# A change to a kernel

A Trainium2 kernel in Tile for eight cores. Each change is traced through the code before it is run; then its result is given, and at the end why.

## The inputs

From the reference program:

~~~python
D_MODEL = 1024
BATCH = 1
SEQ = 512
DEPTH = 2
MLA_HEADS = 8
MLA_NOPE = 64
MLA_ROPE = 32
MLA_V = 64
Q_LORA = 256
KV_LORA = 256
DIFF_HEADS = 4
DIFF_D = 64
D_FF = 4 * D_MODEL
MLA_WIDTH = MLA_HEADS * MLA_V
DIFF_WIDTH = DIFF_HEADS * 2 * DIFF_D
D_MIX = MLA_WIDTH + DIFF_WIDTH
OFF_CQ = 0
OFF_CKV = OFF_CQ + Q_LORA
OFF_KR = OFF_CKV + KV_LORA
OFF_DQ = OFF_KR + MLA_ROPE
OFF_DK = OFF_DQ + DIFF_HEADS * 2 * DIFF_D
OFF_DV = OFF_DK + DIFF_HEADS * 2 * DIFF_D
P_IN = OFF_DV + DIFF_HEADS * 2 * DIFF_D
Q_BLOCK = 128
ROPE_THETA = 10000.0
EPS = 1e-6
SUBLN_EPS = 1e-5
kernel_name = "hybrid_mla_diffattn_alibi_encoder"
_drawn_inputs = setup_float32
def setup_float32(seed: int = 0) -> dict:
    key = jax.random.key(0)
    ks = jax.random.split(key, 18)
    f32 = jnp.float32
    L = DEPTH
    def w(k, shape, fan_in):
        return jax.random.normal(k, shape, f32) * (fan_in ** -0.5)
    def gain(k, shape):
        return 1.0 + 0.01 * jax.random.normal(k, shape, f32)
    return {
        "x": jax.random.normal(ks[0], (BATCH, SEQ, D_MODEL), f32),
        "w_in": w(ks[1], (L, D_MODEL, P_IN), D_MODEL),
        "g_mix": gain(ks[2], (L, D_MODEL)),
        "g_q": gain(ks[3], (L, Q_LORA)),
        "g_kv": gain(ks[4], (L, KV_LORA)),
        "w_uq": w(ks[5], (L, Q_LORA, MLA_HEADS * (MLA_NOPE + MLA_ROPE)), Q_LORA),
        "w_ukv": w(ks[6], (L, KV_LORA, MLA_HEADS * (MLA_NOPE + MLA_V)), KV_LORA),
        "lam_q1": 0.1 * jax.random.normal(ks[7], (L, DIFF_D), f32),
        "lam_k1": 0.1 * jax.random.normal(ks[8], (L, DIFF_D), f32),
        "lam_q2": 0.1 * jax.random.normal(ks[9], (L, DIFF_D), f32),
        "lam_k2": 0.1 * jax.random.normal(ks[10], (L, DIFF_D), f32),
        "g_sub": gain(ks[11], (L, 2 * DIFF_D)),
        "w_out": w(ks[12], (L, D_MIX, D_MODEL), D_MIX),
        "g_mlp": gain(ks[13], (L, D_MODEL)),
        "w_up": w(ks[14], (L, D_MODEL, D_FF), D_MODEL),
        "w_down": w(ks[15], (L, D_FF, D_MODEL), D_FF),
        "g_final": gain(ks[16], (D_MODEL,)),
    }
def setup_float32(seed=0):
    import zlib
    import numpy as np
    out = dict(_drawn_inputs(seed))
    spreads = {}
    factors = {'g_mix': 5.301,
     'g_q': 8.0,
     'g_kv': 8.0,
     'lam_q2': 4.606,
     'g_sub': 26.975,
     'g_mlp': 5.051,
     'g_final': 32.244}
    for name, (base, spread) in spreads.items():
        noise = np.random.default_rng([zlib.crc32(name.encode()), seed]).standard_normal(out[name].shape)
        drawn = base * np.exp(spread * noise) if base else spread * noise
        out[name] = __import__('jax').numpy.asarray(drawn.astype(out[name].dtype))
    for name, factor in factors.items():
        out[name] = (out[name] * factor).astype(out[name].dtype)
    return out
def setup_inputs():
    return {k: jnp.asarray(v).astype(jnp.bfloat16) for k, v in setup_float32(0).items()}
~~~

## The kernel

This version passes the check below. Parts that the changes do not touch are left out, as marked.

~~~python
import math
import ml_dtypes
import numpy as np
import concourse.bass as bass
from concourse import mybir
BF = mybir.dt.bfloat16
F16 = mybir.dt.float16
F32 = mybir.dt.float32
AF = mybir.ActivationFunctionType
ALU = mybir.AluOpType
AX = mybir.AxisListType
ET = mybir.EngineType
GROUPS = [list(range(8))]
ALL8 = ("core_a", "core_b", "hbm")
D, S, L = 1024, 512, 2
OFF_DQ, OFF_DK, OFF_DV = 544, 1056, 1568
EPS, SUBLN_EPS = 1e-6, 1e-5
QSCALE = 96.0**-0.5
HW = 256
CH = [(0, 256), (256, 128), (384, 128)]
US = 16.0
USF = 256.0
# ... lines 23 to 39 left out
class Ops:
    LAT = 190
    def __init__(self):
        self.ops = []
        self.boost = 0
    def add(self, eng, dur, fn, deps=(), alloc=None, frees=(), at=0, lat=None):
        alts = eng if isinstance(eng, dict) else {eng: dur}
        o = dict(
            alts=alts, fn=fn, deps=[d for d in deps if d is not None], alloc=alloc, frees=list(frees),
            at=at, lat=self.LAT if lat is None else lat, i=len(self.ops), boost=self.boost,
        )
        self.ops.append(o)
        return o
    def run(self, banks):
        ops = self.ops
# ... lines 55 to 58 left out
        free, left, live = {}, list(ops), dict(banks)
# ... lines 60 to 85 left out
        return sorted(ops, key=lambda o: (o["start"], o["i"]))
def kernel(tc, ins, outs):
    nc = tc.nc
    pid = nc.partition_id()
    head, half = pid // 2, pid % 2
# ... lines 91 to 95 left out
    d_strips = nc.inline_tensor(strips_np, name="c_strips")
# ... lines 97 to 106 left out
    ):
        def sb(name, shape, dt=BF, tag=None):
            return pool.tile(shape, dt, name=name, tag=tag or name)
        def ps(shape, dt=F32, tag="mm"):
            return psum.tile(shape, dt, name=tag, tag=tag, bufs={"mm": 6, "pa": 1, "pb": 1}[tag])
        def wk(name, shape, dt, bufs=2, tag=None):
            return work.tile(shape, dt, name=name, tag=tag or name, bufs=bufs)
        U = [
            sb(f"U{i}", [128, 4, 8, 128], F16, tag=None if i else "WU") for i in range(2 * L + 1)
        ]
        SG = [None] + [sb(f"SG{i}", [8, S], F32) for i in range(1, 2 * L + 1)]
        DD = [sb(f"DD{l}", [128, 8, 2, 128], F16) for l in range(L)]
        KA = [sb(f"KA{l}", [128, S], F16) for l in range(L)]
        OD = [sb(f"OD{l}", [128, 8, HW], F16) for l in range(L)]
        OM = [[sb(f"OM{l}_{o}", [128, 4, w], F16) for o, w in CH] for l in range(L)]
        R8 = [[sb(f"R8{l}_{o}", [128, 8, w], F16) for o, w in CH] for l in range(L)]
        shared = [t[:] for t in (*U[1:], *SG[1:], *DD, *KA, *OD, *sum(OM, []), *sum(R8, []))]
        def load(t, src, eng=None):
            (eng or nc.sync).dma_start(out=t, in_=src)
        def rows(ap):
            return ap.rearrange("(k p) f -> p k f", p=128)
        ident, ident16 = sb("ident", [128, 128]), sb("ident16", [128, 128], F16)
        ident32 = sb("ident32", [128, 128], F32)
        xt = sb("xt", [128, 4, D], tag="WDN")
        grow = sb("grow", [56, 128])
        WL, WD, UQ, UKV, WOM, WOD, WU, WDN = {}, {}, {}, {}, {}, {}, {}, {}
        def load_lora(l):
            wl = WL[l]
            load(wl[:, :, 0:256], rows(w_in[l, :, bass.ds(half * 256, 256)]))
            load(wl[:, :, 256:288], rows(w_in[l, :, 512:544]))
        def load_diff(l):
            wd = WD[l]
            load(wd[:, 1], rows(w_in[l, :, bass.ds(OFF_DK + head * 128, 128)]))
            load(wd[:, 0], rows(w_in[l, :, bass.ds(OFF_DQ + head * 128, 128)]))
            load(wd[:, 2], rows(w_in[l, :, bass.ds(OFF_DV + head * 128, 128)]))
        def load_mla(l):
            uq, ukv = sb(f"UQ{l}", [128, 2, 128]), sb(f"UKV{l}", [128, 2, 128])
            load(uq[:, :, 0:96], rows(ins["w_uq"][l, :, bass.ds(pid * 96, 96)]))
            load(ukv[:], rows(ins["w_ukv"][l, :, bass.ds(pid * 128, 128)]))
            UQ[l], UKV[l] = uq, ukv
        def rot_mla(l):
            uq = UQ[l]
            nc.gpsimd.tensor_scalar(uq[:, :, 96:112], uq[:, :, 80:96], -1.0, None, op0=ALU.mult)
            nc.gpsimd.tensor_copy(uq[:, :, 112:128], uq[:, :, 64:80])
        def load_out(l):
            wod, wom = sb(f"WOD{l}", [128, 4, 128], tag="WOD"), sb(f"WOM{l}", [128, 4, 128], tag="WOM")
            load(wod[:], rows(ins["w_out"][l, 512:1024, :]))
            for r in range(8):
                load(
                    wom[r * 16 : (r + 1) * 16, :, :],
                    ins["w_out"][l, r * 64 : (r + 1) * 64, :].rearrange("(t p) f -> p t f", p=16),
                )
            WOD[l], WOM[l] = wod, wom
        def load_mlp(l):
            for k in range(0, 8, 2):
                load(WU[l][:, k : k + 2, :], rows(ins["w_up"][l, k * 128 : (k + 2) * 128, :]))
            for k in range(4):
                load(WDN[l][:, k, :], ins["w_down"][l, k * 128 : (k + 1) * 128, :])
        def new_qkv(l):
            WL[l] = sb(f"WL{l}", [128, 8, 288], tag="WL")
            WD[l] = sb(f"WD{l}", [128, 3, 8, 128], tag="WD")
        def new_mlp(l):
            WU[l] = sb(f"WU{l}", [128, 8, 512], tag="WU")
            WDN[l] = sb(f"WDN{l}", [128, 4, D], tag="WDN")
        def mark(tiles, gate):
            for t in tiles:
                nc.gpsimd.tensor_copy(t, gate)
        def const(name, shape, v, dt=F32):
            t = sb(name, shape, dt)
            nc.gpsimd.memset(t[:], v)
            return t
        ones = sb("ones", [128, 256])
# ... lines 179 to 194 left out
        load_lora(0)
        load(WD[0][:, 1], rows(w_in[0, :, bass.ds(OFF_DK + head * 128, 128)]))
        load(ident16[:], d_ident16[:, :])
        load(ident32[:], d_ident32[:, :])
        cstok = sb("cstok", [128, 64], F32)
        load(cstok[:], d_cstok[bass.ds(head * 128, 128), :])
        load(WD[0][:, 0], rows(w_in[0, :, bass.ds(OFF_DQ + head * 128, 128)]))
        strip = sb("strip", [128, 640], F16)
        load(
            strip[:],
            d_strips[bass.ds(head, 1), :, bass.ds(256 - half * 256, 640)].rearrange(
                "a p f -> (a p) f"
            ),
        )
        load(WD[0][:, 2], rows(w_in[0, :, bass.ds(OFF_DV + head * 128, 128)]))
        lamv, sel = sb("lamv", [2 * L, 2, 64]), sb("sel", [2 * L, L], F32)
        for i, nm in enumerate(("lam_q1", "lam_k1", "lam_q2", "lam_k2")):
            load(lamv[(i // 2) * L : (i // 2 + 1) * L, i % 2, :], ins[nm][:, :], nc.gpsimd)
        load(sel[:], d_sel[:, :], nc.gpsimd)
        load(grow[16:32, :], ins["g_mlp"][:, :].rearrange("l (t p) -> (l t) p", p=128), nc.gpsimd)
        load(grow[32:40, :], ins["g_final"][:].rearrange("(t p) -> t p", p=128), nc.gpsimd)
        load(grow[40:42, :], ins["g_sub"][:, :], nc.gpsimd)
        load_mla(0)
# ... lines 218 to 220 left out
        DV = [sb(f"dv{l}", [128, 4, 128], F16, tag="dv") for l in range(L)]
        VT = [sb(f"vt{l}", [128, 4, 64], F16, tag="vt") for l in range(L)]
        DK = [sb(f"dk{l}", [128, S], F16, tag="dk") for l in range(L)]
        DQ = [sb(f"dq{l}", [128, HW], F16, tag="dq") for l in range(L)]
        QA = [sb(f"qa{l}", [128, S], F16, tag="qa") for l in range(L)]
        RB = [sb(f"rb{i % 2}_{i}", [128, S], F32, tag=f"rb{i % 2}") for i in range(2 * L)]
        RCOL = {i: sb(f"rcol{i}", [128, 4], F32) for i in range(0, 2 * L + 1, 2)}
        MS = {i: sb(f"ms{i}", [128, 4], F32) for i in range(0, 2 * L + 1, 2)}
# ... lines 229 to 234 left out
        gl = [sb(f"gl{l}", [128, 2], F32) for l in range(L)]
        gsub, gmlp_own, neglam, gout = (
            [sb(f"{n}{l}", [128, 1], F32) for l in range(L)] for n in ("gsub", "gmlpo", "neglam", "gout")
        )
        nsem = L * (2 + 6 * len(CH))
        with tc.collective(replica_groups=GROUPS, shared_outs=shared, sems=nsem) as cc:
            free_sems = list(cc.sems)
            ops = Ops()
            add = ops.add
            PE, ACT, DVE, POOL, SP, NET = "pe", "act", "dve", "pool", "sp", "net"
            def bcast(dst, src, sem=None, **kw):
                s = sem or free_sems.pop(0)
                inc = cc.remote_dma_broadcast_einops(dst, src, remote_sem=s, **kw)
                if sem is None:
                    cc.wait_inc(s, inc, acquire=[dst])
                return inc
            def either(n, sbuf16=False):
                return {ACT: 172 + 0.6 * n, DVE: (64 + 0.53 * n) if sbuf16 else (66 + 1.05 * n)}
            def copy_out(e, out, in_, scale=None):
                if e == ACT:
                    nc.scalar.activation(out, in_, AF.Copy, scale=1.0 if scale is None else scale)
                elif scale is None:
                    nc.vector.tensor_copy(out, in_)
                else:
                    nc.vector.tensor_scalar(out, in_, scale, None, op0=ALU.mult)
            def accumulate(out, pairs):
                n = len(pairs)
                for i, (a, b) in enumerate(pairs):
                    nc.tensor.matmul(out, a, b, start=(i == 0), stop=(i == n - 1))
            T = {}
            def toks(c):
                return slice(CH[c][0], CH[c][0] + CH[c][1])
            def blocks(c):
                return slice(CH[c][0] // 128, (CH[c][0] + CH[c][1]) // 128)
            bank_a, bank_b = ps([128, 4, 128], tag="pa"), ps([128, 2, 4, 64], tag="pb")
            idle = bank_b[:, 1].rearrange("p a b -> p (a b)")
            def po(u):
                return bank_a[:, u, :] if u < 4 else bank_b[:, 0, u - 4, :]
            def matmuls(key, shape, cols, pairs, deps, dt=F32, at=0):
                def fn(e):
                    T[key] = ps(shape, dt)
                    accumulate(T[key][:], pairs())
                return add(PE, cols * COLNS, fn, deps, alloc="mm", at=at)
            COLNS, FILL = 0.46, 0.6
            XAT = [2900, 3950, 4750, 5550]
            def gains_first(e):
                T["g"] = ps([128, 16], BF)
                nc.tensor.transpose(T["g"][:], grow[0:16, :], ident[0:16, 0:16])
            def gains_first_out(e):
                nc.vector.tensor_scalar(gmix[:], T["g"][:, 0:8], 1.0 / US, None, op0=ALU.mult)
# ... lines 285 to 300 left out
                def tr(e):
                    p = T["x", c, k] = ps([128, 2, 128], BF)
                    for t in range(2):
                        nc.tensor.transpose(
                            p[:, t, :],
                            xt[:, 2 * c + t, k * 128 : (k + 1) * 128],
                            ident[:],
                        )
                def ev(e):
                    copy_out(e, U[0][:, 2 * c : 2 * c + 2, k, :], T["x", c, k][:], gmix[:, k : k + 1])
# ... lines 311 to 314 left out
            UOK = {(0, c): xok[o // HW] for c, (o, w) in enumerate(CH)}
# ... lines 316 to 333 left out
                def ln(e):
                    T["lc", i, c] = wk("lc", [128, n], F32, bufs=3)
                    nc.scalar.activation(T["lc", i, c][:], MS[i][:, cs], AF.Ln)
                def ex(e):
                    nc.scalar.activation(
                        RCOL[i][:, cs], T["lc", i, c][:], AF.Exp, bias=ln_us[:], scale=-0.5
                    )
# ... lines 341 to 344 left out
            def rstd_rows(i, c, deps):
                w = CH[c][1]
                def ln(e):
                    T["lg", i, c] = wk("lg", [128, w], F32, bufs=3)
                    nc.scalar.activation(
                        T["lg", i, c][:], T["rr", i, c][:], AF.Ln, bias=eps_c[:], scale=1.0 / D
                    )
                def ex(e):
                    nc.scalar.activation(
                        RB[i][:, toks(c)], T["lg", i, c][:], AF.Exp, bias=lnus_c[:], scale=-0.5
                    )
                boost, ops.boost = ops.boost, 20000
                o = matmuls(
                    ("rr", i, c),
                    [128, w],
                    4 * w,
                    lambda: [(ones32[:], SG[i][:, toks(c)])],
                    deps,
                )
                o = add(ACT, 100 + 0.8 * w, ex, [add(ACT, 110 + 0.8 * w, ln, [o], frees=["mm"])])
                ops.boost = boost
                return o
# ... lines 367 to 376 left out
                def ev(e):
                    copy_out(e, RB[0][:, t * 128 : t * 128 + 128], T["sr", t][:])
# ... lines 379 to 388 left out
            RR = {(0, c): sr[blocks(c)] for c in range(len(CH))}
            RC = {(0, c): [CC0[o // HW]] for c, (o, w) in enumerate(CH)}
            H = [sb(f"H0_{c}", [128, w], F32) for c, (o, w) in enumerate(CH)]
            def own_slab(c):
                o, w = CH[c]
                def tr(e):
                    p = T["own", c] = ps([128, w], BF)
                    for t in range(w // 128):
                        nc.tensor.transpose(
                            p[:, t * 128 : (t + 1) * 128],
                            xt[:, o // 128 + t, bass.ds(pid * 128, 128)],
                            ident[:],
                        )
# ... lines 402 to 405 left out
            HOK = [own_slab(c) for c in range(len(CH))]
            def gains_rest(e):
                T["gr"] = ps([128, 42], BF)
                nc.tensor.transpose(T["gr"][:], grow[0:42, :], ident[0:42, 0:42])
# ... lines 410 to 413 left out
            GTL = add(DVE, 90, lambda e: nc.vector.tensor_copy(gTl[:], T["grl"][:]), [o], frees=["mm"])
            o = add(PE, 60, gains_rest, alloc="mm", at=9000)
            GT = add(DVE, 117, lambda e: nc.vector.tensor_copy(gT[:], T["gr"][:]), [o], frees=["mm"])
            GL = [
# ... lines 418 to 439 left out
            GOWN = add(POOL, 1100, own_gains, [GT], at=12000)
# ... lines 441 to 449 left out
            def lambdas_mm(e):
                T["lam"] = ps([128, L])
                nc.tensor.matmul(
                    T["lam"][:], lams[:].to_broadcast([2 * L, 128]), sel[:], start=True, stop=True
                )
            def lambdas(e):
                for l in range(L):
                    nc.vector.tensor_scalar(
                        neglam[l][:], T["lam"][:, l : l + 1], -lam_init[l], None, op0=ALU.add
                    )
            o = add(PE, 60, lambdas_mm, [o], alloc="mm")
            NLAM = add(DVE, 140, lambdas, [o], frees=["mm"])
            ROT = {0: add(POOL, 400, lambda e: rot_mla(0), at=15000)}
            def mixer_in(l, c, W):
                i, w = 2 * l, CH[c][1]
                dk = matmuls(
                    ("dk", l, c),
                    [128, w],
                    8 * w,
                    lambda: [(WD[l][:, 1, k, :], U[i][:, blocks(c), k, :]) for k in range(8)],
                    UOK[i, c] + [W],
                    at=10000 if l == 0 else 0,
                )
                DKOK[l, c] = add(
# ... lines 474 to 502 left out
            DKOK, DVOK, UPEND = {}, {}, {}
            def lora(l, W):
                ops.boost = 5000
                i = 2 * l
                both = sum((UOK[i, c] for c in range(len(CH))), [])
                cols = sum((RC[i, c] for c in range(len(CH))), [])
                mm = matmuls(
                    ("pl", l),
                    [128, 288],
                    8 * 288,
                    lambda: [
                        (
                            U[i][:, bass.ds(head, 1), k, :].rearrange("p a f -> p (a f)"),
                            WL[l][:, k, :],
                        )
                        for k in range(8)
                    ],
                    both + [W],
                    at=8300 if l == 0 else 0,
                )
                def own_stats(e):
                    T["ro"], T["me"] = wk("ro", [128, 1], F32), wk("me", [128, 1], F32)
                    nc.gpsimd.tensor_scalar(
                        T["me"][:], MS[i][:, bass.ds(head, 1)], EPS / US**2, None, op0=ALU.mult
                    )
                    nc.gpsimd.tensor_copy(T["ro"][:], RCOL[i][:, bass.ds(head, 1)])
                st = add(POOL, 300, own_stats, cols)
                def sumsq(e):
                    T["ss"], jk = wk("ss", [128, 3], F32), wk("jk", [128, 256], F32, bufs=1)
                    nc.scalar.activation(
                        jk[:], T["pl", l][:, 0:256], AF.Square, accum_out=T["ss"][:, 0:1]
                    )
                def ln(e):
                    nc.scalar.activation(
                        T["ss"][:, 1:2], T["ss"][:, 0:1], AF.Ln, bias=T["me"][:], scale=1.0 / 256
                    )
                def ex(e):
                    nc.scalar.activation(T["ss"][:, 2:3], T["ss"][:, 1:2], AF.Exp, scale=-0.5)
                s = add(ACT, 360, sumsq, [mm])
                s = add(ACT, 190, ln, [s, st])
                s = add(ACT, 95, ex, [s])
                def scaled(e):
                    T["cl"] = wk("cl", [128, 256], F16)
                    copy_out(e, T["cl"][:], T["pl", l][:, 0:256], T["ss"][:, 2:3])
                def rope_a(e):
                    T["kr"], T["ka"] = wk("kr", [128, 32], F32), wk("ka", [128, 32], F32)
                    nc.vector.tensor_scalar(T["kr"][:], T["pl", l][:, 256:288], T["ro"][:], None, op0=ALU.mult)
                def rope_b(e):
                    T["kb"] = kb = wk("kb", [128, 32], F32)
                    kr = T["kr"]
                    nc.gpsimd.tensor_tensor(T["ka"][:], kr[:], cstok[:, 0:32], op=ALU.mult)
                    nc.gpsimd.tensor_tensor(kb[:, 0:16], kr[:, 16:32], cstok[:, 32:48], op=ALU.mult)
                    nc.gpsimd.tensor_tensor(kb[:, 16:32], kr[:, 0:16], cstok[:, 48:64], op=ALU.mult)
                    T["krb"] = wk("krb", [128, 2, 32], F16)
                    for r in range(2):
                        nc.gpsimd.tensor_tensor(T["krb"][:, r], T["ka"][:], kb[:], op=ALU.add)
                cl = add({ACT: 330, DVE: 392}, 0, scaled, [s])
                kr = add(POOL, 700, rope_b, [add(DVE, 100, rope_a, [mm, st])])
                def tr(e):
                    p = T["lt", l] = ps([128, 3, 128], F16)
                    for t in range(2):
                        nc.tensor.transpose(p[:, t, :], T["cl"][:, t * 128 : (t + 1) * 128], ident16[:])
                def tr_k(e):
                    nc.tensor.transpose(
                        T["lt", l][0:64, 2, :], T["krb"][:].rearrange("p a f -> p (a f)"), ident16[:]
                    )
                def ls(e):
                    T["ls"] = wk("ls", [128, 2, 128], F16)
                    nc.vector.tensor_tensor(
                        T["ls"][:],
                        T["lt", l][:, 0:2, :],
                        gl[l][:].unsqueeze(2).to_broadcast([128, 2, 128]),
                        op=ALU.mult,
                    )
                def ks(e):
                    T["ks"] = wk("ks", [64, 64], F16)
                    copy_out(e, T["ks"][:], T["lt", l][0:64, 2, bass.ds(half * 64, 64)])
                t0 = add(PE, 130, tr, [cl], alloc="mm")
                t1 = add(PE, 70, tr_k, [kr, t0])
                e0 = add(DVE, 335, ls, [t0, GL[l]])
                e1 = add({ACT: 104, DVE: 98}, 0, ks, [t1], frees=["mm", "mm"])
                def send(e):
                    e2 = free_sems.pop(0)
                    inc = bcast(DD[l][:], T["ls"][:], sem=e2, repeat="R p t f -> S p R t f")
                    inc += bcast(KA[l][64:128, :], T["ks"][:], sem=e2, repeat="R p f -> S p (R f)")
                    cc.wait_inc(e2, inc, acquire=[DD[l][:], KA[l][64:128, :]])
                DDOK[l] = add(NET, 1700, send, [e0, e1])
                ops.boost = 0
                mq = matmuls(
                    ("dq", l),
                    [128, 2, 128],
                    8 * HW,
                    lambda: [
                        (
                            WD[l][:, 0, k, :],
                            U[i][:, bass.ds(half * 2, 2), k, :],
                        )
                        for k in range(8)
                    ],
                    both + [W],
                    at=11600 if l == 0 else 0,
                )
                DQOK[l] = add(
                    DVE,
                    335,
                    lambda e: nc.vector.scalar_tensor_tensor(
                        DQ[l][:],
                        T["dq", l][:].rearrange("p a f -> p (a f)"),
                        -0.125,
                        RB[i][:, bass.ds(half * HW, HW)],
                        op0=ALU.mult,
                        op1=ALU.mult,
                    ),
                    [mq] + sum((RR[i, c] for c in range(len(CH))), []),
                    frees=["mm"],
                )
            DDOK, DQOK = {}, {}
            def mla_in(l):
                dd = [DDOK[l], ROT[l]]
                q = matmuls(
                    ("mq", l),
                    [128, S],
                    2 * S,
                    lambda: [(UQ[l][:, k, :], DD[l][:, 0:8:2, k, :]) for k in range(2)],
                    dd,
                )
# ... lines 629 to 669 left out
            def attention(l):
                qok, vok = mla_in(l)
                dvok = sum((DVOK[l, c] for c in range(len(CH))), [])
                def scores(u):
                    p = T["s", u] = ps([128, S])
                    if u < 4:
                        t, m = u // 2, u % 2
                        r = slice(64 * m, 64 * m + 64)
                        nc.tensor.matmul(
                            p[:], DQ[l][r, t * 128 : (t + 1) * 128], DK[l][r, :], start=True, stop=True
                        )
                    else:
                        q = u - 4
                        nc.tensor.matmul(
                            p[:], QA[l][:, q * 128 : (q + 1) * 128], KA[l][:, :], start=True, stop=True
                        )
                def row_max(u):
                    nb = T["nb", u] = wk("nb", [128, 1], F32, bufs=4)
                    if u < 4:
                        t = u // 2
                        sc = T["sc", u] = wk("sc", [128, S], F32, bufs=4)
                        nc.vector.tensor_tensor_reduce(
                            sc[:],
                            T["s", u][:],
                            strip[:, 128 - 128 * t : 640 - 128 * t],
                            1.0,
                            3.0e38,
                            ALU.add,
                            ALU.min,
                            nb[:],
                        )
                    else:
                        nc.vector.tensor_reduce(nb[:], T["s", u][:], axis=AX.X, op=ALU.max, negate=True)
                def expo(u):
                    src, sign = (T["sc", u], -1.0) if u < 4 else (T["s", u], 1.0)
# ... lines 705 to 715 left out
                def probs(u, e):
                    T["pt", u] = wk("pt", [128, 4, 128], F16, bufs=4)
                    copy_out(e, T["pt", u][:], T["tp", u][:])
                def values(u):
                    V = DV[l] if u < 4 else VT[l]
                    accumulate(
                        po(u), [(T["pt", u][:, k, :], V[:, k, :]) for k in range(4)]
                    )
                X, V = {}, {}
                for u in range(8):
                    d = [DQOK[l]] + [DKOK[l, c] for c in range(len(CH))] if u < 4 else qok[(u - 4) // 2]
                    s = add(PE, S * COLNS + 10, lambda e, u=u: scores(u), d, alloc="mm")
                    m = add(DVE, 610, lambda e, u=u: row_max(u), [s], frees=["mm"] if u < 4 else [])
                    X[u] = add(
                        ACT, 670, lambda e, u=u: expo(u), [m], frees=["mm"] if u >= 4 else []
                    )
                    t = add(PE, 270, lambda e, u=u: transposes(u), [X[u]], alloc="mm")
                    p = add(
                        either(S, True), 0, lambda e, u=u: probs(u, e), [t], frees=["mm"]
                    )
                    V[u] = add(
# ... lines 737 to 741 left out
                def ratio_a(t, e):
                    T["rs", t] = wk("rs", [128, 3], F32)
                    nc.vector.reciprocal(T["rs", t][:, 0:1], T["mm", 2 * t + 1][:])
                def ratio_b(t, e):
                    r, s0 = T["rs", t], T["mm", 2 * t]
                    nc.gpsimd.tensor_scalar(
                        r[:, 1:2], r[:, 0:1], neglam[l][:], s0[:], op0=ALU.mult, op1=ALU.mult
                    )
                    nc.gpsimd.tensor_scalar(
                        r[:, 2:3], s0[:], s0[:], SUBLN_EPS, op0=ALU.mult, op1=ALU.mult
                    )
                def map0(t, e):
                    T["od", t] = wk("od", [128, 128], F32)
                    copy_out(e, T["od", t][:], po(2 * t))
                def combine(t, e):
                    nc.vector.scalar_tensor_tensor(
                        T["od", t][:],
                        po(2 * t + 1),
                        T["rs", t][:, 1:2],
                        T["od", t][:],
                        op0=ALU.mult,
                        op1=ALU.add,
                    )
                def sumsq(t, e):
                    T["s1", t], oj = wk("s1", [128, 3], F32), wk("oj", [128, 128], F32)
                    nc.scalar.activation(
                        oj[:], T["od", t][:], AF.Square, accum_out=T["s1", t][:, 0:1]
                    )
                def ln(t, e):
                    s = T["s1", t]
                    nc.scalar.activation(
                        s[:, 1:2], s[:, 0:1], AF.Ln, bias=T["rs", t][:, 2:3], scale=1.0 / 128
                    )
                def ex(t, e):
                    s = T["s1", t]
                    nc.scalar.activation(s[:, 2:3], s[:, 1:2], AF.Exp, scale=-0.5)
                def normed(t, e):
                    T["on", t] = wk("on", [128, 128], F16)
                    if e == POOL:
                        nc.gpsimd.tensor_scalar(
                            T["on", t][:], T["od", t][:], T["s1", t][:, 2:3], None, op0=ALU.mult
                        )
                    else:
                        copy_out(e, T["on", t][:], T["od", t][:], T["s1", t][:, 2:3])
                def back(t, e):
                    if t == 0:
                        T["ot"] = ps([128, HW], F16)
                    nc.tensor.transpose(T["ot"][:, t * 128 : (t + 1) * 128], T["on", t][:], ident16[:])
                def gained(e):
                    T["odt"] = wk("odt", [128, HW], F16)
                    copy_out(e, T["odt"][:], T["ot"][:], gsub[l][:])
                ops.boost = 3000
                prev = None
                for t in range(2):
                    ra = add(DVE, 75, lambda e, t=t: ratio_a(t, e), [X[2 * t + 1]])
                    rb = add(POOL, 560, lambda e, t=t: ratio_b(t, e), [ra, NLAM])
                    m0 = add(either(128), 0, lambda e, t=t: map0(t, e), [V[2 * t]])
                    cb = add(
                        DVE, 263, lambda e, t=t: combine(t, e), [V[2 * t + 1], m0, rb]
                    )
                    o = add(ACT, 300, lambda e, t=t: sumsq(t, e), [cb])
                    o = add(ACT, 190, lambda e, t=t: ln(t, e), [o])
                    o = add(ACT, 95, lambda e, t=t: ex(t, e), [o])
                    o = add({ACT: 260, DVE: 200, POOL: 480}, 0, lambda e, t=t: normed(t, e), [o])
                    prev = add(
                        PE, 70, lambda e, t=t: back(t, e), [o, prev], alloc=None if t else "mm"
                    )
                o = add({ACT: 330, DVE: 200}, 0, gained, [prev, GOWN], frees=["mm"])
                ODOK[l] = add(
                    NET, 1456, lambda e: bcast(OD[l][:], T["odt"][:], repeat="R p f -> S p R f"), [o],
                )
                def rsum(u, e):
                    T["rm", u] = wk("rm", [128, 1], F32, bufs=4)
                    nc.vector.reciprocal(T["rm", u][:], T["mm", u][:])
                def onorm(u, e):
                    T["om", u] = wk("om", [128, 64], F16, bufs=4)
                    copy_out(e, T["om", u][:], po(u), T["rm", u][:])
                def oback(c, i, e):
                    if i == 0:
                        T["omp", c] = ps([64, CH[c][1]], F16)
                    u = 4 + blocks(c).start + i
                    nc.tensor.transpose(
# ... lines 824 to 851 left out
            ODOK, OMOK = {}, {}
            ROW = {}
            def publish(i, c, src, deps, gain, frees):
                w = CH[c][1]
                def gained(e):
                    T["hg", i, c] = wk("hg", [128, w], F32, bufs=4)
                    nc.gpsimd.tensor_scalar(T["hg", i, c][:], H[c][:], gain[:], None, op0=ALU.mult)
# ... lines 859 to 891 left out
                sok = add(
                    NET,
                    30,
                    lambda e: bcast(
                        SG[i][:, toks(c)], T["row", i, c][:], repeat="R p f -> S (R p) f"
                    ),
                    [s],
                )
                UOK[i, c] = [uok]
                return sok
            def out_proj(l, c):
                i = 2 * l + 1
                ops.boost = (3000, 1500, 0)[c]
                o_, w = CH[c]
                q = slice(o_ % HW, o_ % HW + w)
                def od(e):
                    p = T["op", l, c] = ps([128, w])
                    for h in range(4):
                        nc.tensor.matmul(
                            p[:], WOD[l][:, h, :], OD[l][:, 2 * h + o_ // HW, q], start=(h == 0), stop=False
                        )
                def om(e):
                    p = T["op", l, c]
                    for t in range(4):
                        nc.tensor.matmul(
                            p[:], WOM[l][:, t, :], OM[l][c][:, t, :], start=False, stop=(t == 3)
                        )
                o = add(PE, 8 * w * COLNS, lambda e: (od(e), om(e)), [ODOK[l], OMOK[l, c]], alloc="mm")
                sok = publish(i, c, ("op", l, c), [o], gmlp_own[l], ["mm"])
                RR[i, c] = [rstd_rows(i, c, [sok])]
            def mlp(l, c, W):
                i = 2 * l + 1
                acts, w = [], CH[c][1]
                ops.boost = (15000, 7500, 0)[c]
                def relu(m, e):
                    T["re", c, m] = wk("relu", [128, w], F16, bufs=3)
                    nc.vector.scalar_tensor_tensor(
                        T["re", c, m][:], T["up", l, c, m][:], 0.0, RB[i][:, toks(c)], op0=ALU.max, op1=ALU.mult
                    )
                def sq(m, e):
# ... lines 932 to 1008 left out
                def tr(g, e):
                    p = T["fp", t, g] = ps([128, 4, 128], F16)
                    for k in range(4):
                        nc.tensor.transpose(
                            p[:, k, :],
                            uf[:, t, 4 * g + k, :],
                            ident16[:],
                        )
# ... lines 1017 to 1038 left out
            W = None
            for l in range(L):
# ... lines 1041 to 1045 left out
                def fetch_mlp(e, l=l):
                    new_mlp(l)
                    g = DD[l][0:1, 7, 1, 124:128]
                    mark(
                        [
# ... lines 1051 to 1054 left out
                    )
                    load_mlp(l)
                ops.boost = 0
                used = [DDOK[l], DQOK[l]] + HOK
                for c in range(len(CH)):
                    used += UOK[2 * l, c] + DVOK[l, c] + [DKOK[l, c]]
                W = add(POOL, 250, fetch_mlp, used)
                for c in range(len(CH)):
                    out_proj(l, c)
                ops.boost = 0
                if l + 1 < L:
                    def fetch_next(e, l=l):
                        new_qkv(l + 1)
                        wd, wl = WD[l + 1], WL[l + 1]
                        g = RB[2 * l + 1][0:1, S - 4 : S]
                        mark([wd[0:1, 0:3, 0, 0:1].rearrange("p a b -> p (a b)")], g[:, 0:3])
                        mark([wl[0:1, 0, 254:258]], g)
                        load_diff(l + 1)
                        load_lora(l + 1)
                        load_mla(l + 1)
                        load_out(l + 1)
                    WN = add(POOL, 250, fetch_next, UOK[2 * l + 1, 2] + RR[2 * l + 1, 2])
                    ROT[l + 1] = add(POOL, 400, lambda e, l=l: rot_mla(l + 1), [WN], at=0)
                for c in range(len(CH)):
                    sok = mlp(l, c, W)
                    j = 2 * l + 2
                    if l + 1 < L:
                        RC[j, c] = [rstd_cols(j, c, [sok])]
                        RR[j, c] = [rstd_rows(j, c, [sok])]
                    else:
                        RC[j, c] = [rstd_cols(j, c, [sok], ln_us=lnusf_c)]
                if l + 1 < L:
                    W = WN
# ... lines 1088 to 1103 left out
~~~

## The check

Each version is built for the chip and then run in the instruction-level simulator with its race detector on. The run must end, and the outputs must be finite and agree with the reference within bounds. A version can fail by a data race, a semaphore race, a deadlock, NaN or inf, wrong values, a read of memory that it has not written, or a refusal by the build. The simulator fills memory that was never written with NaN and refuses most reads of bytes that still belong to an earlier tile. Tile gives a tile its slot at its first write; tiles of one tag take their slots in the order in which the code first writes them, while other ready work may be reordered; a deadlock over slots is found when the kernel is built.

## Change 1, to the kernel above

~~~diff
--- before.py
+++ after.py
@@ -117,10 +117,10 @@
         SG = [None] + [sb(f"SG{i}", [8, S], F32) for i in range(1, 2 * L + 1)]
         DD = [sb(f"DD{l}", [128, 8, 2, 128], F16) for l in range(L)]
         KA = [sb(f"KA{l}", [128, S], F16) for l in range(L)]
-        OD = [sb(f"OD{l}", [128, 8, HW], F16) for l in range(L)]
+        OD = [[sb(f"OD{l}_{t}", [128, 8, 128], F16) for t in range(2)] for l in range(L)]
         OM = [[sb(f"OM{l}_{o}", [128, 4, w], F16) for o, w in CH] for l in range(L)]
         R8 = [[sb(f"R8{l}_{o}", [128, 8, w], F16) for o, w in CH] for l in range(L)]
-        shared = [t[:] for t in (*U[1:], *SG[1:], *DD, *KA, *OD, *sum(OM, []), *sum(R8, []))]
+        shared = [t[:] for t in (*U[1:], *SG[1:], *DD, *KA, *sum(OD, []), *sum(OM, []), *sum(R8, []))]
         def load(t, src, eng=None):
             (eng or nc.sync).dma_start(out=t, in_=src)
         def rows(ap):
@@ -134,6 +134,10 @@
             wl = WL[l]
             load(wl[:, :, 0:256], rows(w_in[l, :, bass.ds(half * 256, 256)]))
             load(wl[:, :, 256:288], rows(w_in[l, :, 512:544]))
+        def swap_lora(l):
+            wl = WL[l]
+            nc.gpsimd.tensor_copy(wl[:, :, 288:304], wl[:, :, 272:288])
+            nc.gpsimd.tensor_copy(wl[:, :, 304:320], wl[:, :, 256:272])
         def load_diff(l):
             wd = WD[l]
             load(wd[:, 1], rows(w_in[l, :, bass.ds(OFF_DK + head * 128, 128)]))
@@ -163,7 +167,7 @@
             for k in range(4):
                 load(WDN[l][:, k, :], ins["w_down"][l, k * 128 : (k + 1) * 128, :])
         def new_qkv(l):
-            WL[l] = sb(f"WL{l}", [128, 8, 288], tag="WL")
+            WL[l] = sb(f"WL{l}", [128, 8, 320], tag="WL")
             WD[l] = sb(f"WD{l}", [128, 3, 8, 128], tag="WD")
         def new_mlp(l):
             WU[l] = sb(f"WU{l}", [128, 8, 512], tag="WU")
@@ -199,10 +203,10 @@
         cstok = sb("cstok", [128, 64], F32)
         load(cstok[:], d_cstok[bass.ds(head * 128, 128), :])
         load(WD[0][:, 0], rows(w_in[0, :, bass.ds(OFF_DQ + head * 128, 128)]))
-        strip = sb("strip", [128, 640], F16)
+        strip = sb("strip", [128, 768], F16)
         load(
             strip[:],
-            d_strips[bass.ds(head, 1), :, bass.ds(256 - half * 256, 640)].rearrange(
+            d_strips[bass.ds(head, 1), :, bass.ds(128 - half * 128, 768)].rearrange(
                 "a p f -> (a p) f"
             ),
         )
@@ -236,7 +240,7 @@
         gsub, gmlp_own, neglam, gout = (
             [sb(f"{n}{l}", [128, 1], F32) for l in range(L)] for n in ("gsub", "gmlpo", "neglam", "gout")
         )
-        nsem = L * (2 + 6 * len(CH))
+        nsem = L * (3 + 6 * len(CH))
         with tc.collective(replica_groups=GROUPS, shared_outs=shared, sems=nsem) as cc:
             free_sems = list(cc.sems)
             ops = Ops()
@@ -459,6 +463,7 @@
                     )
             o = add(PE, 60, lambdas_mm, [o], alloc="mm")
             NLAM = add(DVE, 140, lambdas, [o], frees=["mm"])
+            SWAP = {0: add(POOL, 500, lambda e: swap_lora(0), at=7600)}
             ROT = {0: add(POOL, 400, lambda e: rot_mla(0), at=15000)}
             def mixer_in(l, c, W):
                 i, w = 2 * l, CH[c][1]
@@ -508,8 +513,8 @@
                 cols = sum((RC[i, c] for c in range(len(CH))), [])
                 mm = matmuls(
                     ("pl", l),
-                    [128, 288],
-                    8 * 288,
+                    [128, 320],
+                    8 * 320,
                     lambda: [
                         (
                             U[i][:, bass.ds(head, 1), k, :].rearrange("p a f -> p (a f)"),
@@ -517,7 +522,7 @@
                         )
                         for k in range(8)
                     ],
-                    both + [W],
+                    both + [W, SWAP[l]],
                     at=8300 if l == 0 else 0,
                 )
                 def own_stats(e):
@@ -544,27 +549,33 @@
                 def scaled(e):
                     T["cl"] = wk("cl", [128, 256], F16)
                     copy_out(e, T["cl"][:], T["pl", l][:, 0:256], T["ss"][:, 2:3])
-                def rope_a(e):
-                    T["kr"], T["ka"] = wk("kr", [128, 32], F32), wk("ka", [128, 32], F32)
-                    nc.vector.tensor_scalar(T["kr"][:], T["pl", l][:, 256:288], T["ro"][:], None, op0=ALU.mult)
-                def rope_b(e):
-                    T["kb"] = kb = wk("kb", [128, 32], F32)
-                    kr = T["kr"]
-                    nc.gpsimd.tensor_tensor(T["ka"][:], kr[:], cstok[:, 0:32], op=ALU.mult)
-                    nc.gpsimd.tensor_tensor(kb[:, 0:16], kr[:, 16:32], cstok[:, 32:48], op=ALU.mult)
-                    nc.gpsimd.tensor_tensor(kb[:, 16:32], kr[:, 0:16], cstok[:, 48:64], op=ALU.mult)
-                    T["krb"] = wk("krb", [128, 2, 32], F16)
-                    for r in range(2):
-                        nc.gpsimd.tensor_tensor(T["krb"][:, r], T["ka"][:], kb[:], op=ALU.add)
+                def rope(e):
+                    T["kr"] = wk("kr", [128, 2, 2, 32], F16)
+                    nc.vector.scalar_tensor_tensor(
+                        T["kr"][:],
+                        T["pl", l][:, 256:320]
+                        .rearrange("p (a f) -> p a f", a=2)
+                        .unsqueeze(2)
+                        .to_broadcast([128, 2, 2, 32]),
+                        T["ro"][:],
+                        cstok[:]
+                        .rearrange("p (a f) -> p a f", a=2)
+                        .unsqueeze(2)
+                        .to_broadcast([128, 2, 2, 32]),
+                        op0=ALU.mult,
+                        op1=ALU.mult,
+                    )
                 cl = add({ACT: 330, DVE: 392}, 0, scaled, [s])
-                kr = add(POOL, 700, rope_b, [add(DVE, 100, rope_a, [mm, st])])
+                kr = add(DVE, 200, rope, [mm, st])
                 def tr(e):
-                    p = T["lt", l] = ps([128, 3, 128], F16)
+                    p = T["lt", l] = ps([128, 2, 128], F16)
                     for t in range(2):
                         nc.tensor.transpose(p[:, t, :], T["cl"][:, t * 128 : (t + 1) * 128], ident16[:])
                 def tr_k(e):
-                    nc.tensor.transpose(
-                        T["lt", l][0:64, 2, :], T["krb"][:].rearrange("p a f -> p (a f)"), ident16[:]
+                    T["lk", l] = ps([64, 128])
+                    accumulate(
+                        T["lk", l][:],
+                        [(T["kr"][:, a].rearrange("p d f -> p (d f)"), ident16[:]) for a in range(2)],
                     )
                 def ls(e):
                     T["ls"] = wk("ls", [128, 2, 128], F16)
@@ -576,11 +587,11 @@
                     )
                 def ks(e):
                     T["ks"] = wk("ks", [64, 64], F16)
-                    copy_out(e, T["ks"][:], T["lt", l][0:64, 2, bass.ds(half * 64, 64)])
+                    copy_out(e, T["ks"][:], T["lk", l][:, bass.ds(half * 64, 64)])
                 t0 = add(PE, 130, tr, [cl], alloc="mm")
-                t1 = add(PE, 70, tr_k, [kr, t0])
-                e0 = add(DVE, 335, ls, [t0, GL[l]])
-                e1 = add({ACT: 104, DVE: 98}, 0, ks, [t1], frees=["mm", "mm"])
+                t1 = add(PE, 130, tr_k, [kr], alloc="mm")
+                e0 = add(DVE, 335, ls, [t0, GL[l]], frees=["mm", "mm"])
+                e1 = add({ACT: 104, DVE: 98}, 0, ks, [t1], frees=["mm"])
                 def send(e):
                     e2 = free_sems.pop(0)
                     inc = bcast(DD[l][:], T["ls"][:], sem=e2, repeat="R p t f -> S p R t f")
@@ -588,34 +599,36 @@
                     cc.wait_inc(e2, inc, acquire=[DD[l][:], KA[l][64:128, :]])
                 DDOK[l] = add(NET, 1700, send, [e0, e1])
                 ops.boost = 0
-                mq = matmuls(
-                    ("dq", l),
-                    [128, 2, 128],
-                    8 * HW,
-                    lambda: [
-                        (
-                            WD[l][:, 0, k, :],
-                            U[i][:, bass.ds(half * 2, 2), k, :],
-                        )
-                        for k in range(8)
-                    ],
-                    both + [W],
-                    at=11600 if l == 0 else 0,
-                )
-                DQOK[l] = add(
-                    DVE,
-                    335,
-                    lambda e: nc.vector.scalar_tensor_tensor(
-                        DQ[l][:],
-                        T["dq", l][:].rearrange("p a f -> p (a f)"),
-                        -0.125,
-                        RB[i][:, bass.ds(half * HW, HW)],
-                        op0=ALU.mult,
-                        op1=ALU.mult,
-                    ),
-                    [mq] + sum((RR[i, c] for c in range(len(CH))), []),
-                    frees=["mm"],
-                )
+                for t in range(2):
+                    cs = [0] if t == 0 else [1, 2]
+                    mq = matmuls(
+                        ("dq", l, t),
+                        [128, 128],
+                        8 * 140,
+                        lambda t=t: [
+                            (
+                                WD[l][:, 0, k, :],
+                                U[i][:, bass.ds(half + 2 * t, 1), k, :].rearrange("p a f -> p (a f)"),
+                            )
+                            for k in range(8)
+                        ],
+                        sum((UOK[i, c] for c in cs), []) + [W],
+                        at=11600 if l == 0 else 0,
+                    )
+                    DQOK[l, t] = add(
+                        DVE,
+                        200,
+                        lambda e, t=t: nc.vector.scalar_tensor_tensor(
+                            DQ[l][:, t * 128 : (t + 1) * 128],
+                            T["dq", l, t][:],
+                            -0.125,
+                            RB[i][:, bass.ds(half * 128 + t * HW, 128)],
+                            op0=ALU.mult,
+                            op1=ALU.mult,
+                        ),
+                        [mq] + sum((RR[i, c] for c in cs), []),
+                        frees=["mm"],
+                    )
             DDOK, DQOK = {}, {}
             def mla_in(l):
                 dd = [DDOK[l], ROT[l]]
@@ -691,7 +704,7 @@
                         nc.vector.tensor_tensor_reduce(
                             sc[:],
                             T["s", u][:],
-                            strip[:, 128 - 128 * t : 640 - 128 * t],
+                            strip[:, 256 - 256 * t : 768 - 256 * t],
                             1.0,
                             3.0e38,
                             ALU.add,
@@ -723,7 +736,7 @@
                     )
                 X, V = {}, {}
                 for u in range(8):
-                    d = [DQOK[l]] + [DKOK[l, c] for c in range(len(CH))] if u < 4 else qok[(u - 4) // 2]
+                    d = [DQOK[l, u // 2]] + [DKOK[l, c] for c in range(len(CH))] if u < 4 else qok[(u - 4) // 2]
                     s = add(PE, S * COLNS + 10, lambda e, u=u: scores(u), d, alloc="mm")
                     m = add(DVE, 610, lambda e, u=u: row_max(u), [s], frees=["mm"] if u < 4 else [])
                     X[u] = add(
@@ -784,32 +797,31 @@
                     else:
                         copy_out(e, T["on", t][:], T["od", t][:], T["s1", t][:, 2:3])
                 def back(t, e):
-                    if t == 0:
-                        T["ot"] = ps([128, HW], F16)
-                    nc.tensor.transpose(T["ot"][:, t * 128 : (t + 1) * 128], T["on", t][:], ident16[:])
-                def gained(e):
-                    T["odt"] = wk("odt", [128, HW], F16)
-                    copy_out(e, T["odt"][:], T["ot"][:], gsub[l][:])
-                ops.boost = 3000
-                prev = None
+                    T["ot", t] = ps([128, 128], F16)
+                    nc.tensor.transpose(T["ot", t][:], T["on", t][:], ident16[:])
+                def gained(t, e):
+                    T["odt", t] = wk("odt", [128, 128], F16)
+                    copy_out(e, T["odt", t][:], T["ot", t][:], gsub[l][:])
                 for t in range(2):
+                    ops.boost = 0 if t else 3000
                     ra = add(DVE, 75, lambda e, t=t: ratio_a(t, e), [X[2 * t + 1]])
                     rb = add(POOL, 560, lambda e, t=t: ratio_b(t, e), [ra, NLAM])
                     m0 = add(either(128), 0, lambda e, t=t: map0(t, e), [V[2 * t]])
-                    cb = add(
-                        DVE, 263, lambda e, t=t: combine(t, e), [V[2 * t + 1], m0, rb]
-                    )
+                    cb = add(DVE, 263, lambda e, t=t: combine(t, e), [V[2 * t + 1], m0, rb])
                     o = add(ACT, 300, lambda e, t=t: sumsq(t, e), [cb])
                     o = add(ACT, 190, lambda e, t=t: ln(t, e), [o])
                     o = add(ACT, 95, lambda e, t=t: ex(t, e), [o])
                     o = add({ACT: 260, DVE: 200, POOL: 480}, 0, lambda e, t=t: normed(t, e), [o])
-                    prev = add(
-                        PE, 70, lambda e, t=t: back(t, e), [o, prev], alloc=None if t else "mm"
-                    )
-                o = add({ACT: 330, DVE: 200}, 0, gained, [prev, GOWN], frees=["mm"])
-                ODOK[l] = add(
-                    NET, 1456, lambda e: bcast(OD[l][:], T["odt"][:], repeat="R p f -> S p R f"), [o],
-                )
+                    o = add(PE, 70, lambda e, t=t: back(t, e), [o], alloc="mm")
+                    o = add({ACT: 260, DVE: 135}, 0, lambda e, t=t: gained(t, e), [o, GOWN], frees=["mm"])
+                    ODOK[l, t] = add(
+                        NET,
+                        728,
+                        lambda e, t=t: bcast(
+                            OD[l][t][:], T["odt", t][:], repeat="R p f -> S p R f"
+                        ),
+                        [o],
+                    )
                 def rsum(u, e):
                     T["rm", u] = wk("rm", [128, 1], F32, bufs=4)
                     nc.vector.reciprocal(T["rm", u][:], T["mm", u][:])
@@ -903,12 +915,14 @@
                 i = 2 * l + 1
                 ops.boost = (3000, 1500, 0)[c]
                 o_, w = CH[c]
-                q = slice(o_ % HW, o_ % HW + w)
                 def od(e):
                     p = T["op", l, c] = ps([128, w])
                     for h in range(4):
                         nc.tensor.matmul(
-                            p[:], WOD[l][:, h, :], OD[l][:, 2 * h + o_ // HW, q], start=(h == 0), stop=False
+                            p[:],
+                            WOD[l][:, h, :],
+                            OD[l][min(c, 1)][:, 2 * h + (c > 1) : 2 * h + 1 + (c != 1), :],
+                            start=(h == 0), stop=False
                         )
                 def om(e):
                     p = T["op", l, c]
@@ -916,13 +930,13 @@
                         nc.tensor.matmul(
                             p[:], WOM[l][:, t, :], OM[l][c][:, t, :], start=False, stop=(t == 3)
                         )
-                o = add(PE, 8 * w * COLNS, lambda e: (od(e), om(e)), [ODOK[l], OMOK[l, c]], alloc="mm")
+                o = add(PE, 8 * w * COLNS, lambda e: (od(e), om(e)), [ODOK[l, min(c, 1)], OMOK[l, c]], alloc="mm")
                 sok = publish(i, c, ("op", l, c), [o], gmlp_own[l], ["mm"])
                 RR[i, c] = [rstd_rows(i, c, [sok])]
             def mlp(l, c, W):
                 i = 2 * l + 1
                 acts, w = [], CH[c][1]
-                ops.boost = (15000, 7500, 0)[c]
+                ops.boost = (5000, 2500, 0)[c]
                 def relu(m, e):
                     T["re", c, m] = wk("relu", [128, w], F16, bufs=3)
                     nc.vector.scalar_tensor_tensor(
@@ -1055,7 +1069,7 @@
                     )
                     load_mlp(l)
                 ops.boost = 0
-                used = [DDOK[l], DQOK[l]] + HOK
+                used = [DDOK[l], DQOK[l, 0], DQOK[l, 1]] + HOK
                 for c in range(len(CH)):
                     used += UOK[2 * l, c] + DVOK[l, c] + [DKOK[l, c]]
                 W = add(POOL, 250, fetch_mlp, used)
@@ -1074,6 +1088,7 @@
                         load_mla(l + 1)
                         load_out(l + 1)
                     WN = add(POOL, 250, fetch_next, UOK[2 * l + 1, 2] + RR[2 * l + 1, 2])
+                    SWAP[l + 1] = add(POOL, 500, lambda e, l=l: swap_lora(l + 1), [WN], lat=0)
                     ROT[l + 1] = add(POOL, 400, lambda e, l=l: rot_mla(l + 1), [WN], at=0)
                 for c in range(len(CH)):
                     sok = mlp(l, c, W)
~~~

### Trace

1. The hunks in order.
   - `OD` becomes two tiles per layer, `[128, 8, 128]`, and the `shared` list flattens them.
   - `swap_lora` is new: two Pool copies into `wl` columns 288:320. `WL` widens from 288 to 320.
   - `strip` goes from 640 to 768 columns with a new start offset. `nsem` grows from `L * (2 + ...)` to `L * (3 + ...)`.
   - `SWAP[0]` is added, and the `pl` matmul becomes 320 wide and waits on `SWAP[l]`.
   - `rope_a`/`rope_b` become one DVE `rope`. `tr` shrinks, `tr_k` accumulates into a new tile `lk`, and the `frees` lists change.
   - `dq` is split by `t`, keyed `DQOK[l, t]`. The strip slice in `row_max` and the dependencies of the scores follow.
   - The diff-attention tail (`back`, `gained`, broadcast) is split by `t`; `ODOK[l, t]`.
   - `out_proj` indexes `OD` anew; the `mlp` boosts fall; `used` and `SWAP[l + 1]` are updated.

2. Does the new query split agree between `DQ`, `RB` and `strip`? Old block for `t` is 2·half+t; new block is half+2t.
   - `U[i][:, bass.ds(half + 2 * t, 1), k, :]` gives blocks 0 and 2 for half 0, 1 and 3 for half 1.
   - `RB` starts at `half * 128 + t * HW`: 0, 256 or 128, 384. Those are the same tokens.
   - The old absolute strip start was (256−256·half)+(128−128t) = 384−128·(2·half+t). The new one is (128−128·half)+(256−256t) = 384−128·(half+2t). Both are 384−128·block.
   - The highest column loaded is 128+768 = 896 for half 0, equal to the old 256+640. The slices 256:768 and 0:512 lie inside 768.

   The three agree.

3. Are the dependencies of the split `dq` enough? For t=0 the block is 0 or 1, inside chunk 0 (tokens 0:256), and `cs = [0]`. For t=1 it is 2 or 3, chunks 1 and 2, and `cs = [1, 2]`. The scores for u=0,1 wait on `DQOK[l, 0]`, u=2,3 on `DQOK[l, 1]`, and read `DQ` columns `t * 128`. The lambdas bind `t=t`; `cs` is consumed at once. The operands are [128,128] by [128,128] into a 512-byte F32 row.

4. Does `out_proj` pick the right slabs? Rank R = 2h+half sends block half+2t into `OD[l][t][:, R, :]`.
   - c=0: `OD[l][0]`, slice 2h:2h+2, giving blocks 0 and 1, width 256.
   - c=1: `OD[l][1]`, slice 2h:2h+1, block 2.
   - c=2: `OD[l][1]`, slice 2h+1:2h+2, block 3.

   At h=0, c=2 the slice is 1:2; at h=3 it is 7:8. All are in range. The three-dimensional moving operand into a flat output has the form that `dk` uses. The dependency is `ODOK[l, min(c, 1)]`, the broadcast that fills that tile.

5. Do the semaphores suffice? Per layer `send` pops one and the two `OD` broadcasts pop two, where there was one. That is one more, and `nsem` rises by one per layer, 40 to 42. Each `OD` broadcast has its own semaphore and `acquire=[dst]`, with dst a separate tile, so one half's arrivals cannot meet the other's wait. Each layer owns its `OD` tiles, so no earlier reader is overwritten remotely.

6. Are columns 288:320 of `WL` written before the matmul reads them? Layer 0: `load_lora(0)` is issued before the ops, writes 0:288, and the copies read 272:288 and 256:272. Layer 1: `SWAP[1]` depends on `WN`, whose `fetch_next` creates `WL[1]` and calls `load_lora(1)`. Tile tracks the read of DMA-written bytes, and `pl` lists `SWAP[l]`. Could the Pool wait on the DMA circularly? The mark that gates that load is an earlier Pool instruction, and `load_lora` precedes `load_out` on sync. No cycle appears.

7. Is the rope arithmetic the same?
   - Old: kr[0:32]·cs[0:32], plus kr[16:32]·cs[32:48] and kr[0:16]·cs[48:64].
   - New: group a=0 is 256:288 times cs[0:32]. Group a=1 is 288:304 (raw 16:32) times cs[32:48] and 304:320 (raw 0:16) times cs[48:64].

   The matmul with `ident16` over a=0,1 gives kr transposed and summed, [64,128], with the duplicate in partitions 32:64 as before. `ks` reads 64 columns at `half * 64`.

8. Is `rope` legal? `in0` is PSUM F32, `in1` is SBUF F32, the scalar a [128,1] SBUF tile; the Trainium skill's PSUM page allows one PSUM tensor input on VectorE. The output is F16 in SBUF, so the rule on narrow PSUM writes does not apply. Inputs have three free dimensions (a, a zero-step repeat, f), with partitions in dim 0. The two-SBUF-input quadrant hazard needs two SBUF tensors; only one is present. Whether the builder caps the dimensions of this instruction below three is not printed; the skill describes a 4-D operand layout, which fits.

9. `tr_k`: lhsT [128,64] F16, moving `ident16` [128,128], out F32 in its own bank, `start` at a=0 and `stop` at a=1. The 2-byte transposes of `lt` use another tile, so their clearing of bits cannot break this group. `pl` occupies 1280 bytes, within one 2 KiB bank.

10. Do the bank counts balance? `pl`, `lt`, `lk` allocate three; `e0` frees two, `e1` one. However, `e0` does not depend on `rope`, which also reads `pl`. Could the bank be reused early? The counter in `Ops` only shapes the issue order. Tile releases `pl` after all its accessors, `rope` included. Could that hang? `rope` lists only `mm` and `st`; it can run while a PE write waits for the slot if neither they nor anything ahead of it on DVE waits for that write. Each `dq` and `ot` tile allocates one and frees one. The body of `run` is left out.

11. Removed and renamed names: `T["ot", t]`, `T["odt", t]` and `T["on", t]` are written in `back`, `gained`, `normed` before their reads. `odt` has two slots for two tiles per layer; layer 1 waits for layer 0's sends. `fetch_mlp` reuses U0's slot, and `used` names both `DQOK` entries, so all `dq` reads of U0 precede it. Space: WL +512 bytes, strip +256, `odt` −512, rope scratch −512; no growth. The boosts change the priorities in `Ops`; the rest of `mlp` is left out.

12. Weighing: indices, tokens, semaphores and first writes all match. The riskiest new access is the `pl` read of columns 288:320, closed by `both + [W, SWAP[l]]` after the two copies. The residual risks are the three-dimensional broadcast operand of `rope` and `pl`'s early free in the scheduler's count, neither shown to fail. The forecast is a pass.

Verdict before the run: it passes the check (chance of passing: 84 in 100).

### Result

The version was refused by the build.

~~~text
AssertionError: scalar_tensor_tensor: in0 lowers to [[320, 128], [32, 2], [0, 2], [1, 32]], which has 3 free dimensions of more than one element; the compiler back end takes at most two besides the partition dimension (contiguous dimensions merge: slice or rearrange the operand so that they do, or issue one scalar_tensor_tensor per outer index) (the compiler back end: "ScalarTensorTensor instruction requires 2D or 3D inputs")
~~~

## Trying a fix

Step 8 left open whether this instruction takes three free dimensions, and the build says it takes at most two. The refused in0 is the read of `T["pl", l][:, 256:320]` in `rope`: 320 is the row of the widened `pl`, [32, 2] the groups a, [0, 2] the repeat made by `unsqueeze(2)` and `to_broadcast`, [1, 32] the columns. The zero step sits between the other two, so nothing merges. The `cstok` operand has the same form. A repair has to keep both copies of each product, because `tr_k` needs them in partitions 0:32 and 32:64. One instruction per copy d supplies that: the inputs become 64 contiguous columns, and the output `T["kr"][:, :, d, :]` has two free dimensions. `tr_k` and the layout of `kr` stay.

~~~diff
--- before.py
+++ after.py
@@ -552,18 +552,13 @@
                 def rope(e):
                     T["kr"] = wk("kr", [128, 2, 2, 32], F16)
-                    nc.vector.scalar_tensor_tensor(
-                        T["kr"][:],
-                        T["pl", l][:, 256:320]
-                        .rearrange("p (a f) -> p a f", a=2)
-                        .unsqueeze(2)
-                        .to_broadcast([128, 2, 2, 32]),
-                        T["ro"][:],
-                        cstok[:]
-                        .rearrange("p (a f) -> p a f", a=2)
-                        .unsqueeze(2)
-                        .to_broadcast([128, 2, 2, 32]),
-                        op0=ALU.mult,
-                        op1=ALU.mult,
-                    )
+                    for d in range(2):
+                        nc.vector.scalar_tensor_tensor(
+                            T["kr"][:, :, d, :],
+                            T["pl", l][:, 256:320].rearrange("p (a f) -> p a f", a=2),
+                            T["ro"][:],
+                            cstok[:].rearrange("p (a f) -> p a f", a=2),
+                            op0=ALU.mult,
+                            op1=ALU.mult,
+                        )
                 cl = add({ACT: 330, DVE: 392}, 0, scaled, [s])
                 kr = add(DVE, 200, rope, [mm, st])
~~~

Each input now merges to 64 contiguous elements and each output has two free dimensions, so the limit is met. The two writes cover disjoint quarters of `kr` and together fill it before `tr_k` reads it. No tile, bank or semaphore is added. What remains is what the refusal may have hidden: the early release of `pl` in the scheduler's count, the Pool copies into `WL`, and the separate accumulation in `lk`. None shows a fault in the printed lines, so a pass is likely. Chance of passing: 82 in 100.

The patched version passed the check.

The build accepts the patched version and its simulated run passes; it was not run on a chip. The patch cures the fault for the check and gives up only the single instruction for both copies. The forecast's "disjoint quarters of `kr`" is wrong: each write covers two of the four 32-column quarters, so half of `kr`. The estimate of 200 in `add` was kept. The split `OD`, `dq` and `lk` hunks passed together, none tested alone.

## Why change 1 failed

Neighbouring free dimensions merge only when the outer step equals the inner step times the inner count; a zero step between two real dimensions meets that on neither side. The limit of two free dimensions for this instruction comes from the message. Before the change, `rope_a` read `pl` as one flat run of columns, and the loop `for r in range(2):` made the two copies, so no operand needed a repeat in the middle.

On a chip. The build refuses this version, so no program exists and nothing reaches a chip.

The trace in hindsight. Step 8 went wrong. It counted correctly, "Inputs have three free dimensions (a, a zero-step repeat, f)", and then closed with "the skill describes a 4-D operand layout, which fits". That layout is a general description of an operand; it was taken as the limit of this instruction without support. The Trainium skill's page on DVE scalar operands names `s3s3d3_tt` as three 3-D patterns, a sign that layouts differ between instructions, though that does not settle `scalar_tensor_tensor`.

The printed code offered a caution: the other printed `scalar_tensor_tensor` calls use flattened or two-dimensional operands, and before the change `dq` flattened with `"p a f -> p (a f)"`.

Step 12 named the operand as a residual risk yet ranked the `pl` columns as the riskiest access. The patched version kept those columns, the early free of `pl` and the separate `lk` as they were, and it passed. Step 11's "no growth" holds for the sizes it listed, which sum to −256 bytes.

To carry over. For any `scalar_tensor_tensor`, and above all one whose operand is sliced, strided or broadcast, write each operand as step and count pairs, merge what is contiguous, and check that at most two free dimensions of more than one element remain besides the partitions. A general operand layout does not settle one instruction's limit.
